# Final RMS norm and output of the last tile: 96 rows finished early, the last 32-token group normalised straight from PSUM

A Trainium2 kernel in raw Bass, reviewed for correctness before it was run.

## The reference

~~~python
import jax, jax.numpy as jnp
from jax import lax
import numpy as np
D_MODEL = 1024
BATCH = 1
SEQ = 256
DEPTH = 2
N_EVEN = (DEPTH + 1) // 2
N_ODD = DEPTH // 2
ROPE_THETA = 10000.0
NORM_EPS = 1e-6
MLA_HEADS = 8
MLA_Q_LORA = 384
MLA_KV_LORA = 256
MLA_NOPE = 64
MLA_ROPE = 32
MLA_V = 64
ATTN_Q_BLOCK = 128
MOBA_HEADS = 8
MOBA_HEAD_DIM = 64
MOBA_BLOCK = 256
MOBA_TOPK = 3
MOBA_Q_CHUNK = 32
MOBA_QKV = 3 * MOBA_HEADS * MOBA_HEAD_DIM
SPLIT_POINTS = (MLA_Q_LORA, MLA_Q_LORA + MLA_KV_LORA, MLA_Q_LORA + MLA_KV_LORA + MLA_ROPE)
D_IN_PROJ = MLA_Q_LORA + MLA_KV_LORA + MLA_ROPE + MOBA_QKV
D_MIX = MLA_HEADS * MLA_V + MOBA_HEADS * MOBA_HEAD_DIM
CONV_WIDTH = 31
PEER_HEADS = 8
PEER_N_KEYS = 128
PEER_N_EXPERTS = PEER_N_KEYS * PEER_N_KEYS
PEER_D_KEY = 256
PEER_D_HALF = PEER_D_KEY // 2
PEER_TOPK = 16
PEER_TOKEN_CHUNK = 128
kernel_name = "hybrid_mla_moba_conformer_peer"
def rms_norm(x, g):
    xf = x.astype(jnp.float32)
    y = xf * lax.rsqrt(jnp.mean(xf * xf, axis=-1, keepdims=True) + NORM_EPS)
    return (y * g.astype(jnp.float32)).astype(x.dtype)
def layer_norm(x, g, b):
    xf = x.astype(jnp.float32)
    mu = jnp.mean(xf, axis=-1, keepdims=True)
    var = jnp.mean(jnp.square(xf - mu), axis=-1, keepdims=True)
    y = (xf - mu) * lax.rsqrt(var + NORM_EPS)
    return (y * g.astype(jnp.float32) + b.astype(jnp.float32)).astype(x.dtype)
def rope_angles(positions, dim):
    inv = 1.0 / (ROPE_THETA ** (jnp.arange(0, dim, 2, dtype=jnp.float32) / dim))
    ang = positions.astype(jnp.float32)[..., None] * inv
    return jnp.cos(ang), jnp.sin(ang)
def apply_rope(x, cos, sin):
    d2 = x.shape[-1] // 2
    x1, x2 = x[..., :d2], x[..., d2:]
    c = cos[:, :, None, :].astype(x.dtype)
    s = sin[:, :, None, :].astype(x.dtype)
    return jnp.concatenate([x1 * c - x2 * s, x2 * c + x1 * s], axis=-1)
def causal_attention_swept(q, k, v, scale):
    B, S, H, dk = q.shape
    nq = S // ATTN_Q_BLOCK
    qb = q.reshape(B, nq, ATTN_Q_BLOCK, H, dk).transpose(1, 0, 2, 3, 4)
    kpos = jnp.arange(S)
    def one_block(args):
        i, qi = args
        s = jnp.einsum('bqhd,bkhd->bhqk', qi, k, preferred_element_type=jnp.float32) * scale
        qpos = i * ATTN_Q_BLOCK + jnp.arange(ATTN_Q_BLOCK)
        s = jnp.where(kpos[None, :] <= qpos[:, None], s, -jnp.inf)
        p = jax.nn.softmax(s, axis=-1).astype(v.dtype)
        return jnp.einsum('bhqk,bkhd->bqhd', p, v)
    o = lax.map(one_block, (jnp.arange(nq), qb))
    return o.transpose(1, 0, 2, 3, 4).reshape(B, S, H, v.shape[-1])
def moba_attention(q, k, v):
    B, S, H, d = q.shape
    nb = -(-S // MOBA_BLOCK)
    pad = nb * MOBA_BLOCK - S
    kp = jnp.pad(k, ((0, 0), (0, pad), (0, 0), (0, 0)))
    vp = jnp.pad(v, ((0, 0), (0, pad), (0, 0), (0, 0)))
    k_blocks = kp.reshape(B, nb, MOBA_BLOCK, H, d).transpose(0, 3, 1, 2, 4)
    v_blocks = vp.reshape(B, nb, MOBA_BLOCK, H, d).transpose(0, 3, 1, 2, 4)
    counts = jnp.minimum(MOBA_BLOCK, S - jnp.arange(nb) * MOBA_BLOCK).astype(jnp.float32)
    k_mean = (k_blocks.astype(jnp.float32).sum(axis=3) / counts[None, None, :, None]).astype(k.dtype)
    topk = min(MOBA_TOPK, nb)
    scale = d ** -0.5
    nc = S // MOBA_Q_CHUNK
    qc = q.reshape(B, nc, MOBA_Q_CHUNK, H, d).transpose(1, 0, 2, 3, 4)
    bidx = jnp.arange(B)[:, None, None, None]
    hidx = jnp.arange(H)[None, :, None, None]
    blk_ids = jnp.arange(nb)
    def one_chunk(args):
        c, qi = args
        qpos = c * MOBA_Q_CHUNK + jnp.arange(MOBA_Q_CHUNK)
        own = (c * MOBA_Q_CHUNK) // MOBA_BLOCK
        gate = jnp.einsum('bqhd,bhnd->bhqn', qi, k_mean, preferred_element_type=jnp.float32)
        gate = jnp.where(blk_ids < own, gate, -jnp.inf)
        _, sel = lax.top_k(gate, topk)
        slot_ok = jnp.arange(topk) < own
        kg = k_blocks[bidx, hidx, sel]
        vg = v_blocks[bidx, hidx, sel]
        s_sel = jnp.einsum('bqhd,bhqjkd->bhqjk', qi, kg, preferred_element_type=jnp.float32) * scale
        s_sel = jnp.where(slot_ok[None, None, None, :, None], s_sel, -jnp.inf)
        ko = lax.dynamic_slice_in_dim(k_blocks, own, 1, axis=2)[:, :, 0]
        vo = lax.dynamic_slice_in_dim(v_blocks, own, 1, axis=2)[:, :, 0]
        s_own = jnp.einsum('bqhd,bhkd->bhqk', qi, ko, preferred_element_type=jnp.float32) * scale
        kpos_own = own * MOBA_BLOCK + jnp.arange(MOBA_BLOCK)
        s_own = jnp.where(kpos_own[None, :] <= qpos[:, None], s_own, -jnp.inf)
        s_all = jnp.concatenate([s_sel.reshape(B, H, MOBA_Q_CHUNK, topk * MOBA_BLOCK), s_own], axis=-1)
        p = jax.nn.softmax(s_all, axis=-1).astype(v.dtype)
        p_sel = p[..., :topk * MOBA_BLOCK].reshape(B, H, MOBA_Q_CHUNK, topk, MOBA_BLOCK)
        p_own = p[..., topk * MOBA_BLOCK:]
        return (jnp.einsum('bhqjk,bhqjkd->bqhd', p_sel, vg)
                + jnp.einsum('bhqk,bhkd->bqhd', p_own, vo))
    o = lax.map(one_chunk, (jnp.arange(nc), qc))
    return o.transpose(1, 0, 2, 3, 4).reshape(B, S, H, d)
def hybrid_attention(hn, w_in, q_norm, w_uq, kv_norm, w_ukv, w_out, cos_r, sin_r, cos_m, sin_m):
    B, S, _ = hn.shape
    proj = hn @ w_in
    c_q, c_kv, k_rope, moba_qkv = jnp.split(proj, SPLIT_POINTS, axis=-1)
    q = (rms_norm(c_q, q_norm) @ w_uq).reshape(B, S, MLA_HEADS, MLA_NOPE + MLA_ROPE)
    q_nope, q_pe = q[..., :MLA_NOPE], q[..., MLA_NOPE:]
    q_pe = apply_rope(q_pe, cos_r, sin_r)
    kv = (rms_norm(c_kv, kv_norm) @ w_ukv).reshape(B, S, MLA_HEADS, MLA_NOPE + MLA_V)
    k_nope, v_mla = kv[..., :MLA_NOPE], kv[..., MLA_NOPE:]
    k_pe = apply_rope(k_rope[:, :, None, :], cos_r, sin_r)
    q_full = jnp.concatenate([q_nope, q_pe], axis=-1)
    k_full = jnp.concatenate([k_nope, jnp.broadcast_to(k_pe, (B, S, MLA_HEADS, MLA_ROPE))], axis=-1)
    o_mla = causal_attention_swept(q_full, k_full, v_mla, (MLA_NOPE + MLA_ROPE) ** -0.5)
    mq, mk, mv = jnp.split(moba_qkv, 3, axis=-1)
    mq = apply_rope(mq.reshape(B, S, MOBA_HEADS, MOBA_HEAD_DIM), cos_m, sin_m)
    mk = apply_rope(mk.reshape(B, S, MOBA_HEADS, MOBA_HEAD_DIM), cos_m, sin_m)
    mv = mv.reshape(B, S, MOBA_HEADS, MOBA_HEAD_DIM)
    o_moba = moba_attention(mq, mk, mv)
    o = jnp.concatenate([o_mla.reshape(B, S, MLA_HEADS * MLA_V),
                         o_moba.reshape(B, S, MOBA_HEADS * MOBA_HEAD_DIM)], axis=-1)
    return o @ w_out
def conformer_conv(hn, w_in, b_in, w_dw, b_dw, ln_g, ln_b, w_out, b_out):
    a = hn @ w_in + b_in
    u, gate = jnp.split(a, 2, axis=-1)
    u = u * jax.nn.sigmoid(gate)
    u = lax.conv_general_dilated(u, w_dw[:, None, :], window_strides=(1,),
                                 padding=((CONV_WIDTH - 1, 0),),
                                 dimension_numbers=('NWC', 'WIO', 'NWC'),
                                 feature_group_count=D_MODEL) + b_dw
    u = jax.nn.silu(layer_norm(u, ln_g, ln_b))
    return u @ w_out + b_out
def peer_ffn(hn, w_q, subkeys, u_tab, v_tab):
    B, S, D = hn.shape
    T = B * S
    xt = hn.reshape(T // PEER_TOKEN_CHUNK, PEER_TOKEN_CHUNK, D)
    def one_chunk(xc):
        q = (xc @ w_q).reshape(PEER_TOKEN_CHUNK, PEER_HEADS, 2, PEER_D_HALF)
        s = jnp.einsum('thcd,hcnd->thcn', q, subkeys, preferred_element_type=jnp.float32)
        s_top, i_top = lax.top_k(s, PEER_TOPK)
        cand = s_top[:, :, 0, :, None] + s_top[:, :, 1, None, :]
        cand_idx = i_top[:, :, 0, :, None] * PEER_N_KEYS + i_top[:, :, 1, None, :]
        best, pos = lax.top_k(cand.reshape(PEER_TOKEN_CHUNK, PEER_HEADS, PEER_TOPK * PEER_TOPK), PEER_TOPK)
        idx = jnp.take_along_axis(cand_idx.reshape(PEER_TOKEN_CHUNK, PEER_HEADS, PEER_TOPK * PEER_TOPK), pos, axis=-1)
        g = jax.nn.softmax(best, axis=-1)
        u = u_tab[idx]
        act = jax.nn.gelu(jnp.einsum('td,thkd->thk', xc, u), approximate=False)
        v = v_tab[idx]
        return jnp.einsum('thk,thkd->td', (g * act).astype(v_tab.dtype), v)
    return lax.map(one_chunk, xt).reshape(B, S, D)
def setup_inputs(seed: int = 0) -> dict:
    key = jax.random.key(seed)
    ks = jax.random.split(key, 24)
    f32 = jnp.float32
    def nrm(k, shape, scale):
        return jax.random.normal(k, shape, f32) * scale
    def gain(k, shape):
        return 1.0 + 0.02 * jax.random.normal(k, shape, f32)
    x = jax.random.normal(ks[0], (BATCH, SEQ, D_MODEL), f32)
    offset = jax.random.randint(ks[1], (BATCH, 1), 0, 4096, dtype=jnp.int32)
    positions = offset + jnp.arange(SEQ, dtype=jnp.int32)[None, :]
    return {
        "x": x,
        "positions": positions,
        "norm_mix": gain(ks[2], (DEPTH, D_MODEL)),
        "norm_ffn": gain(ks[3], (DEPTH, D_MODEL)),
        "norm_final": gain(ks[4], (D_MODEL,)),
        "attn_w_in": nrm(ks[5], (N_EVEN, D_MODEL, D_IN_PROJ), D_MODEL ** -0.5),
        "mla_q_norm": gain(ks[6], (N_EVEN, MLA_Q_LORA)),
        "mla_w_uq": nrm(ks[7], (N_EVEN, MLA_Q_LORA, MLA_HEADS * (MLA_NOPE + MLA_ROPE)), MLA_Q_LORA ** -0.5),
        "mla_kv_norm": gain(ks[8], (N_EVEN, MLA_KV_LORA)),
        "mla_w_ukv": nrm(ks[9], (N_EVEN, MLA_KV_LORA, MLA_HEADS * (MLA_NOPE + MLA_V)), MLA_KV_LORA ** -0.5),
        "attn_w_out": nrm(ks[10], (N_EVEN, D_MIX, D_MODEL), 0.5 * D_MIX ** -0.5),
        "conv_w_in": nrm(ks[11], (N_ODD, D_MODEL, 2 * D_MODEL), D_MODEL ** -0.5),
        "conv_b_in": nrm(ks[12], (N_ODD, 2 * D_MODEL), 0.01),
        "conv_w_dw": nrm(ks[13], (N_ODD, CONV_WIDTH, D_MODEL), CONV_WIDTH ** -0.5),
        "conv_b_dw": nrm(ks[14], (N_ODD, D_MODEL), 0.01),
        "conv_ln_g": gain(ks[15], (N_ODD, D_MODEL)),
        "conv_ln_b": nrm(ks[16], (N_ODD, D_MODEL), 0.01),
        "conv_w_out": nrm(ks[17], (N_ODD, D_MODEL, D_MODEL), 0.5 * D_MODEL ** -0.5),
        "conv_b_out": nrm(ks[18], (N_ODD, D_MODEL), 0.01),
        "peer_w_q": nrm(ks[19], (DEPTH, D_MODEL, PEER_HEADS * PEER_D_KEY), D_MODEL ** -0.5),
        "peer_subkeys": nrm(ks[20], (DEPTH, PEER_HEADS, 2, PEER_N_KEYS, PEER_D_HALF), PEER_D_HALF ** -0.5),
        "peer_u": nrm(ks[21], (DEPTH, PEER_N_EXPERTS, D_MODEL), D_MODEL ** -0.5),
        "peer_v": nrm(ks[22], (DEPTH, PEER_N_EXPERTS, D_MODEL), 0.5 * PEER_HEADS ** -0.5),
    }
def reference(x, positions, norm_mix, norm_ffn, norm_final, attn_w_in, mla_q_norm, mla_w_uq,
              mla_kv_norm, mla_w_ukv, attn_w_out, conv_w_in, conv_b_in, conv_w_dw, conv_b_dw,
              conv_ln_g, conv_ln_b, conv_w_out, conv_b_out, peer_w_q, peer_subkeys, peer_u, peer_v):
    cos_r, sin_r = rope_angles(positions, MLA_ROPE)
    cos_m, sin_m = rope_angles(positions, MOBA_HEAD_DIM)
    h = x
    for layer in range(DEPTH):
        hn = rms_norm(h, norm_mix[layer])
        i = layer // 2
        if layer % 2 == 0:
            mix = hybrid_attention(hn, attn_w_in[i], mla_q_norm[i], mla_w_uq[i], mla_kv_norm[i],
                                   mla_w_ukv[i], attn_w_out[i], cos_r, sin_r, cos_m, sin_m)
        else:
            mix = conformer_conv(hn, conv_w_in[i], conv_b_in[i], conv_w_dw[i], conv_b_dw[i],
                                 conv_ln_g[i], conv_ln_b[i], conv_w_out[i], conv_b_out[i])
        h = h + mix
        h = h + peer_ffn(rms_norm(h, norm_ffn[layer]), peer_w_q[layer], peer_subkeys[layer],
                         peer_u[layer], peer_v[layer])
    return rms_norm(h, norm_final)
_drawn_inputs = setup_inputs
def setup_inputs(seed=0):
    import zlib
    import numpy as np
    out = dict(_drawn_inputs(seed))
    spreads = {}
    factors = {'norm_mix': 4.478,
     'norm_ffn': 12.89,
     'norm_final': 8.263,
     'mla_q_norm': 8.0,
     'mla_kv_norm': 8.0,
     'conv_b_in': 35.354,
     'conv_b_dw': 25.738,
     'conv_ln_g': 27.892,
     'conv_ln_b': 54.053,
     'conv_b_out': 20.115}
    for name, (base, spread) in spreads.items():
        noise = np.random.default_rng([zlib.crc32(name.encode()), seed]).standard_normal(out[name].shape)
        drawn = base * np.exp(spread * noise) if base else spread * noise
        out[name] = __import__('jax').numpy.asarray(drawn.astype(out[name].dtype))
    for name, factor in factors.items():
        out[name] = (out[name] * factor).astype(out[name].dtype)
    return out
~~~

## The kernel before

This version passed the check below.

Parts that the change does not touch are left out, as marked.

~~~python
from contextlib import ExitStack
import numpy as np
import concourse.bass as bass
from concourse import mybir
P = 128
SEQ, D = 256, 1024
TILES = SEQ // P
KD = D // P
LAYERS = 2
EPS = 1e-6
THETA = 10000.0
HEADS = 8
Q_LORA, KV_LORA, NOPE, ROPE, VD = 384, 256, 64, 32, 64
QK = NOPE + ROPE
HD = 64
MOBA = HEADS * HD
OFF_KV, OFF_ROPE = Q_LORA, Q_LORA + KV_LORA
OFF_MQ = OFF_ROPE + ROPE
OFF_MK, OFF_MV = OFF_MQ + MOBA, OFF_MQ + 2 * MOBA
D_IN = OFF_MQ + 3 * MOBA
NQ = HEADS * QK
TAPS = 31
KEYS, TOPK, HALF = 128, 16, 128
EXPERTS = KEYS * KEYS
NF = ROPE // 2 + HD // 2
PHASES = LAYERS * TILES
CHUNK = 512
PROJ_CHUNKS = [(n, min(CHUNK, D_IN - n)) for n in range(0, D_IN, CHUNK)]
ATTN_HEADS = 2 * HEADS
QT = 32
QUAD = P // QT
GROUPS = P // QT
PER_GROUP = HEADS // QUAD
ROUNDS = GROUPS * PER_GROUP
GROUP_SLOTS = PER_GROUP * TOPK
SLOTS = GROUPS * GROUP_SLOTS
ALL_SLOTS = PHASES * SLOTS
RING = 7
WTS = 4
DQ = D // QUAD
C_MIX = 0
C_BIN = C_MIX + LAYERS * KD
C_BDW = C_BIN + 2 * KD
C_LNG = C_BDW + KD
C_LNB = C_LNG + KD
C_QN = C_LNB + KD
C_KVN = C_QN + Q_LORA // P
C_TAPS = C_KVN + KV_LORA // P
COLS = C_TAPS + KD * TAPS
K_ID, K_IOTA = 0, P
K_INV = K_IOTA + TOPK
K_ID32 = K_INV + NF
KCOLS = K_ID32 + QT
N_PROJ, N_NORM = 2 + len(PROJ_CHUNKS), 4
N_ROW = 2
J_C, J_U, J_KV, J_QT, J_KT, J_MQT, J_MKT, J_HEAD = 0, 2, 4, 6, 8, 10, 11, 12
J_OT = J_HEAD + 3 * ATTN_HEADS
PAIRS = ATTN_HEADS // 2
J_OT2 = J_HEAD + 3 * PAIRS
J_W = J_OT2 + 2
N_MIX = J_W + 2
J_GLU, J_ACC, J_Z, J_CW = 2, 2 + KD, 4 + KD, 6 + KD
N_CONV = J_CW + 2
SECOND = 3000
PROJ_AT = [0, SECOND]
OUT_AT = SECOND + 6
N_MOBA = 2
MIX_AT = [N_PROJ, N_PROJ + J_OT - N_MOBA + N_NORM - N_ROW + 2]
HEAD_AT = [MIX_AT[0] + J_HEAD - N_MOBA, MIX_AT[1] + J_HEAD]
MOBA_AT = [SECOND + 3, MIX_AT[1] + J_MQT]
NORM_AT = [MIX_AT[0] + J_OT - N_MOBA - N_ROW, MIX_AT[1] + N_MIX]
PROJ_JOB = [[2, 3, 4, 5, 6], [SECOND + 2, NORM_AT[0] + N_NORM, OUT_AT + KD, NORM_AT[0] + N_NORM + 1, SECOND + 5]]
WIN_AT = [3, 1, 0, 2]
CONV_AT = [NORM_AT[1] + N_NORM, NORM_AT[1] + 2 * N_NORM + N_CONV]
NORM_AT += [CONV_AT[0] + N_CONV, CONV_AT[1] + N_CONV]
NORM_AT.append(NORM_AT[PHASES - 1] + N_NORM)
BANKS = 3
PEER = 6000
Q_BANK, T_BANK, S_BANK = PEER, PEER + 1000, PEER + 2000
Q_TURN0, T_TURN0, S_TURN0 = 5, 5, 5
EARLY_Q, EARLY_T, EARLY_S = Q_BANK + Q_TURN0, T_BANK + T_TURN0, S_BANK + S_TURN0
TAPS_JOB = [EARLY_Q + 1 + t + (t + 2) * HEADS for t in range(TILES)]
# ... lines 83 to 96 left out
HEAD_ORDER = [(4, 5, 6, 7, 0, 1, 2, 3), (2, 3, 0, 1, 4, 5, 6, 7), (0, 1, 2, 3, 4, 5, 6, 7), (7, 0, 1, 2, 3, 4, 5, 6)]
STAYED, PART_STAYED, LAST_STAYED = HEADS, HEADS + 1, (PHASES - 1) * HEADS
# ... lines 99 to 110 left out
HEAD_W = KD * 2 * HALF + 2 * KEYS
HEAD_A, HEAD_K = KD // 2 * 2 * HALF, KD * 2 * HALF
STAYED_K = 6
OUT_HEADS = [2, 4, 6, 8, 10, 12, 14]
PAIR_HEADS = [(0, 1), (2, 3), (4, 5), (6, 7), (8, 10), (9, 11), (12, 14), (13, 15)]
PAIR_SLOT = [34 + 6 * q for q in range(PAIRS)]
GLU_ORDER = [0, 1, 2, 6, 7, 5, 3, 4]
GLU_SLOT = [6 + 4 * i for i in range(KD)]
TAPS_FROM, TAPS_TO = 21, 78
DVE_TAPS = [(c, k) for some in ((0, 1, 2), (3, 4)) for k in range(TAPS) for c in some]
PE_TAPS = [(c, k) for c in (6, 7, 5) for k in range(TAPS)]
PE_TAPS_FROM, PE_TAPS_TO = 29, 75
DIAGS = 4
REP_SLOTS = {1: 24, 2: 40, 3: 70}
NORM_SLOT = [94, 95, 95]
FINAL_SLOT = 82
def dve_taps(s):
    m = TAPS_TO - TAPS_FROM
    return DVE_TAPS[(s - TAPS_FROM) * len(DVE_TAPS) // m:(s - TAPS_FROM + 1) * len(DVE_TAPS) // m] if TAPS_FROM <= s < TAPS_TO else []
def pe_taps(s):
    m = PE_TAPS_TO - PE_TAPS_FROM
    return range((s - PE_TAPS_FROM) * len(PE_TAPS) // m, (s - PE_TAPS_FROM + 1) * len(PE_TAPS) // m) if PE_TAPS_FROM <= s < PE_TAPS_TO else ()
def rest_slot(h):
    return 5 + 3 * (h - QUAD)
def streamed(H):
    return PART_STAYED < H < LAST_STAYED
def head_slot(p, h):
    return NORM_SLOT[p - 1] + 3 + 4 * h
def build(nc, x_in, pos_in, cols_in, const_in, mask_in, w_in, w_uq, w_ukv, w_out, c_in, c_out, c_bout,
          heads_in, gains_in, table, out):
    f32, bf16, i32, u32 = mybir.dt.float32, mybir.dt.bfloat16, mybir.dt.int32, mybir.dt.uint32
    ALU, ACT, AX = mybir.AluOpType, mybir.ActivationFunctionType, mybir.AxisListType
    ctx = ExitStack()
    with ctx:
        def sb(name, words, dt=f32):
            return ctx.enter_context(nc.sbuf_tensor(name, [P, words], dt))
        def sem(name):
            return ctx.enter_context(nc.semaphore(name))
# ... lines 149 to 161 left out
        ring = sb("ring", RING * 2 * D + ROUNDS * 2 * KEYS)
        def xt(t):
            return x[:, t * D:(t + 1) * D]
        def row(b):
            return ring[:, b * 2 * D:(b + 1) * 2 * D]
        def scores_of(r, part_=slice(0, P)):
            return ring[part_, RING * 2 * D + r * 2 * KEYS:RING * 2 * D + (r + 1) * 2 * KEYS]
        xn = xns[:, 0:D]
# ... lines 170 to 246 left out
        early_q = [[head[:, i * W2:(i + 1) * W2] for i in range(KD // 2)],
                   [xnr[0][:, 0:W2], xnr[0][:, W2:2 * W2], vmla[1][:, 0:W2], proj[1][:, CHUNK:2 * CHUNK]],
                   [row(6)[:, i * W2:(i + 1) * W2] for i in range(KD // 2)],
                   [ring[:, RING * 2 * D + i * W2:RING * 2 * D + (i + 1) * W2] for i in range(KD // 2)]]
        o_, pp_, left = part["o"], part["pp"], proj[0]
        room_a = [left[:, 0:W2], left[:, W2:2 * W2], left[:, 2 * W2:3 * W2], o_[:, 0:W2]]
        room_b = [pp_[:, 0:W2], pp_[:, W2:2 * W2], part["qT"][:, 0:W2], part["qT"][:, W2:2 * W2]]
        room_d = [kT[:, 0:4, P:SEQ], kT[:, 4:8, P:SEQ], mkT[:, :, P:SEQ], mqT]
        keys_a, keys_b, keys_c = o_[:, W2:W2 + 2 * KEYS], o_[:, W2 + 2 * KEYS:W2 + 4 * KEYS], head[:, HEAD_K:HEAD_W]
        first_q = [room_a, room_b, early_q[0], room_d, room_a, room_b, early_q[0], room_a]
        first_keys = [keys_a, keys_b, keys_c, vmla[1][:, 0:2 * KEYS], keys_a, keys_b, keys_c, keys_a]
        def first_w(H, k):
            piece = first_q[H][k // 2]
            if H == 3:
                return piece[:, k % 2 * 2:(k % 2 + 1) * 2, :].rearrange("p a b -> p (a b)") if k >= 6 else piece[:, k % 2 * 2:(k % 2 + 1) * 2, :]
            return piece[:, k % 2 * 2 * HALF:(k % 2 + 1) * 2 * HALF]
        early_keys = [head[:, HEAD_K:HEAD_W], gident[:, 0:2 * KEYS], proj[1][:, 3 * CHUNK:3 * CHUNK + 2 * KEYS],
                      proj[1][:, 3 * CHUNK + 2 * KEYS:4 * CHUNK]]
        ypsum = ctx.enter_context(nc.psum_tensor("ypsum", [P, D], f32))
        qpsum = ctx.enter_context(nc.psum_tensor("qpsum", [P, CHUNK], f32))
        tpsum = ctx.enter_context(nc.psum_tensor("tpsum", [P, CHUNK], f32))
        spsum = ctx.enter_context(nc.psum_tensor("spsum", [P, CHUNK], f32))
        banks = [ctx.enter_context(nc.psum_tensor(f"bank{b}", [P, CHUNK], f32)) for b in range(BANKS)]
        banks += [qpsum, tpsum, spsum]
        def y_of(G, j):
            return ypsum[j * QT:(j + 1) * QT, G % 2 * CHUNK:G % 2 * CHUNK + DQ]
        ident_in, consts_in = sem("ident_in"), sem("consts_in")
        early_in = sem("early_in")
        first_in = [sem(f"first_in{H}") for H in range(HEADS)]
        x_loaded = [sem(f"x_loaded{t}") for t in range(TILES)]
        win_in = [sem(f"win_in{n}") for n in range(len(PROJ_CHUNKS))]
        uq_in, ukv_in, wout_in = sem("uq_in"), sem("ukv_in"), sem("wout_in")
        head_a_in, head_b_in, keys_in, kept_in = sem("head_a_in"), sem("head_b_in"), sem("keys_in"), sem("kept_in")
        gain_in = sem("gain_in")
        cin_in = [sem(f"cin_in{j}") for j in range(4)]
        cout_a_in, cout_b_in, cbias_in = sem("cout_a_in"), sem("cout_b_in"), sem("cbias_in")
        out_sent = sem("out_sent")
        bank_full = [sem(f"bank_full{b}") for b in range(2 * BANKS)]
        bank_free = [sem(f"bank_free{b}") for b in range(2 * BANKS)]
        dve_step, act_step = sem("dve_step"), sem("act_step")
        rnorm_ready, hn_ready, xn_ready, ones_ready = sem("rnorm_ready"), sem("hn_ready"), sem("xn_ready"), sem("ones_ready")
        cn_ready, rope_ready, qpe_ready = sem("cn_ready"), sem("rope_ready"), sem("qpe_ready")
        max_ready, out_ready = sem("max_ready"), sem("out_ready")
        o_ready, x_mixed = sem("o_ready"), sem("x_mixed")
        tap_ready, tap_used = sem("tap_ready"), sem("tap_used")
        sig_ready, acc_ready, z_ready = sem("sig_ready"), sem("acc_ready"), sem("z_ready")
        head_taken, cout_taken = sem("head_taken"), sem("cout_taken")
        routed = sem("routed")
        best_ready, exp_ready, gates_ready = sem("best_ready"), sem("exp_ready"), sem("gates_ready")
        dot_ready, wts_ready = sem("dot_ready"), sem("wts_ready")
        ring_free, settled = sem("ring_free"), sem("settled")
        row_in = [sem(f"row_in{b}") for b in range(RING)]
        y_taken, final_ready, id_ready = sem("y_taken"), sem("final_ready"), sem("id_ready")
        def full(eng, j):
            eng.wait_ge(bank_full[bank_no(j)], turn_no(j) + 1)
        def emptied(eng, j):
            eng.wait_ge(bank_free[bank_no(j)], turn_no(j) + 1)
        def bank_of(eng, j):
            if turn_no(j):
                eng.wait_ge(bank_free[bank_no(j)], turn_no(j))
            return banks[bank_no(j)]
        def held(eng, signal, count):
            if count > 0:
                eng.wait_ge(signal, count)
        def settle(eng):
            eng.sem_inc(settled, 1)
        class Own:
            def __init__(self, eng, signal):
                self.eng, self.sem, self.n = eng, signal, 0
            def did(self, ins):
                ins.then_inc(self.sem, 1)
                self.n += 1
            def wait(self, back=0):
                self.eng.wait_ge(self.sem, self.n - back)
            def then(self, ins):
                self.did(ins)
                self.wait()
# ... lines 324 to 327 left out
        def _(sp):
            sp.dma_start(ident[:, :], const_in[:, K_ID:K_ID + P]).then_inc(ident_in, 16)
            sp.dma_start(xt(0), x_in[0:P, :]).then_inc(x_loaded[0], 16)
            sp.dma_start(cols[:, :], cols_in[:, :]).then_inc(ident_in, 16)
            for c, (n, w) in enumerate(PROJ_CHUNKS):
                sp.dma_start(win_[c].rearrange("p k n -> p (k n)"), w_in[:, n * KD:(n + w) * KD]).then_inc(win_in[c], 16)
                if c == 0:
                    sp.dma_start(xt(1), x_in[P:SEQ, :]).then_inc(x_loaded[1], 16)
            sp.dma_start(part["uq"], w_uq[:, :]).then_inc(uq_in, 16)
            sp.dma_start(part["ukv"], w_ukv[:, :]).then_inc(ukv_in, 16)
            sp.dma_start(part["wout"], w_out[:, :]).then_inc(wout_in, 16)
            def load_gain(p):
                n = min(p // TILES, LAYERS)
                if p == 0:
                    sp.dma_start(xn, gains_in[n:n + 1, :].to_broadcast([P, D])).then_inc(gain_in, 16)
                else:
                    sp.dma_start(xn[0:1, :], gains_in[n:n + 1, :]).then_inc(gain_in, 16)
            def load_early(s, i):
                at_ = s * HEAD_W + i * W2
                sp.dma_start(early_q[s][i], heads_in[0][:, at_:at_ + W2]).then_inc(early_in, 16)
            def load_early_keys(s):
                sp.dma_start(early_keys[s], heads_in[0][:, s * HEAD_W + HEAD_K:(s + 1) * HEAD_W]).then_inc(early_in, 16)
# ... lines 350 to 358 left out
            def load_piece(H, from_, to, signal):
                at_ = head_no(H) * HEAD_W
                sp.dma_start(head[:, from_:to], heads_in[H // (TILES * HEADS)][:, at_ + from_:at_ + to]).then_inc(signal, 16)
            def load_head_a(H):
                sp.wait_ge(head_taken, H - PART_STAYED)
# ... lines 364 to 374 left out
            def load_conv_out(n):
# ... lines 376 to 378 left out
                if n:
                    sp.wait_ge(cout_taken, 2 * n - 1)
                sp.dma_start(part["cout"][:, 0:m], c_out[:, at_:at_ + m]).then_inc(cout_a_in, 16)
                if n:
                    full(sp, CONV_AT[n - 1] + J_CW)
                sp.dma_start(part["cout"][:, m:2 * m], c_out[:, at_ + m:at_ + 2 * m]).then_inc(cout_b_in, 16)
            def load_conv_bias(t):
                full(sp, CONV_AT[t] + J_ACC)
# ... lines 387 to 429 left out
            for p in range(PHASES):
# ... lines 431 to 437 left out
                if p == 0:
                    n = KD * 2 * 256
                    sp.wait_ge(x_mixed, TILES)
                    for j in range(3):
                        sp.dma_start(part["cin"][:, j * n:(j + 1) * n], c_in[:, j * n:(j + 1) * n]).then_inc(cin_in[j], 16)
                    load_conv_out(0)
                    load_head_a(PART_STAYED + 1)
                    load_head_b(PART_STAYED)
                    load_keys(PART_STAYED)
                    load_head_b(PART_STAYED + 1)
                    sp.dma_start(part["cin"][:, 3 * n:4 * n], c_in[:, 3 * n:4 * n]).then_inc(cin_in[3], 16)
                    load_keys(PART_STAYED + 1)
                if p in (1, 2):
                    load_conv_bias(p - 1)
                    load_conv_out(p)
                if p < 2:
                    for H in range((p + 1) * HEADS + (3 if p == 0 else 1), min((p + 2) * HEADS + 1, LAST_STAYED)):
                        load_head(H)
            for t in range(TILES):
                sp.wait_ge(final_ready, 2 * (t + 1))
                sp.dma_start(out[t * P:(t + 1) * P, :], xt(t)).then_inc(out_sent, 16)
            sp.wait_ge(out_sent, 16 * TILES)
        @block.gpsimd
        def _(pool):
            pool.sem_inc(ring_free, RING)
            for n in range(ALL_SLOTS):
                R, k = divmod(n, TOPK)
                b = n % RING
                if k == 0:
                    pool.wait_ge(routed, R + 1)
                if n < RING:
                    c = WIN_AT.index(n // 2)
                    if n % 2 == 0:
                        full(pool, PROJ_JOB[1][c])
                pool.wait_ge(ring_free, n + 1)
                settle(pool)
                pool.indirect_dma_start(
# ... lines 475 to 477 left out
        def _(pe):
            def mm(o_, l, r, start, stop, **kw):
                return nc.tensor.matmul(o_, l, r, start=start, stop=stop, **kw)
            def transposes(j, srcs, rows_=P):
                bank = bank_of(pe, j)
                for i, s in enumerate(srcs):
# ... lines 484 to 532 left out
            def latents(t):
                J = MIX_AT[t]
# ... lines 535 to 561 left out
            def scores(t, a):
# ... lines 563 to 573 left out
                else:
                    b, s = (a - HEADS) // 2, HD * (a % 2)
                    l, r = mqT[s:s + HD, b, :], mkT[s:s + HD, b, 0:W]
                mm(bank[:, 0:W], l, r, False, True).then_inc(bank_full[bank_no(j)], 1)
            def turn_weights(t, a):
                j = HEAD_AT[t] + 3 * a
# ... lines 580 to 651 left out
            def conv_out(t, i, half):
# ... lines 653 to 662 left out
                else:
                    pe.wait_ge(cbias_in, 16 * (t + 1))
                    mm(bank[:, :], ones[0:1, :], cbias[0:1, n:n + CHUNK], False, True).then_inc(bank_full[bank_no(j)], 1)
            def beside_attention(s):
                if s == 0:
# ... lines 668 to 722 left out
            def gains(p):
                pe.wait_ge(gain_in, 16 * (p + 1))
                for half in range(2):
                    j = NORM_AT[p] + half
                    bank = bank_of(pe, j)
                    mm(bank[:, :], ones[0:1, :], xn[0:1, half * CHUNK:(half + 1) * CHUNK], True, True).then_inc(bank_full[bank_no(j)], 1)
            def turn_input(p):
                if p == 0:
# ... lines 731 to 741 left out
            def early_heads():
                bank = bank_of(pe, EARLY_Q)
                pe.wait_ge(early_in, 16 * QUAD * (KD // 2 + 1))
                for k in range(KD):
                    for s in range(QUAD):
# ... lines 747 to 806 left out
            def add_slot(n):
# ... lines 808 to 810 left out
                for j in range(QUAD):
                    last = mm(y_of(G, j), w, row(b)[:, D + j * DQ:D + (j + 1) * DQ], False, n % GROUP_SLOTS == GROUP_SLOTS - 1,
                              skip_group_check=True)
                last.then_inc(ring_free, 1)
            def heads_at(H, a):
                p, h = divmod(H, HEADS)
# ... lines 817 to 870 left out
            head_turn(1)
            for n in range(ALL_SLOTS):
                p, s = divmod(n, SLOTS)
                if n % GROUP_SLOTS == 0:
                    seed(n // GROUP_SLOTS)
                add_slot(n)
                if p:
                    beside_heads(p, s + SLOTS)
                if p == 0:
                    beside_attention(s)
                if p in (1, 2):
                    beside_conv(p - 1, s)
                for g, at_ in REP_SLOTS.items():
                    if s == at_:
                        replicate(p * GROUPS + g)
                if p + 1 < PHASES:
                    beside_heads(p + 1, s)
                elif s == FINAL_SLOT - 2:
                    gains(PHASES)
        @block.scalar
        def _(act):
            own = Own(act, act_step)
            def run(out_, in_, func=ACT.Copy, **kw):
                return nc.scalar.activation(out_, in_, func, **kw)
            def free(j, ins):
                ins.then_inc(bank_free[bank_no(j)], 1)
            def take(j, out_, n=CHUNK, rows_=P, **kw):
                full(act, j)
                free(j, run(out_, banks[bank_no(j)][0:rows_, 0:n], **kw))
            def take_scaled(j, dst, k0, count, col):
                full(act, j)
                for i in range(count):
                    last = run(dst[:, k0 + i, :], banks[bank_no(j)][:, i * P:(i + 1) * P], scale=cols[:, col + i:col + i + 1])
                free(j, last)
            def turn_rows(t):
                for i in range(2):
                    take_scaled(PROJ_AT[t] + i, hTs[t], 4 * i, 4, C_MIX + 4 * i)
            def project(t, c):
                n, w = PROJ_CHUNKS[c]
                act.wait_ge(rnorm_ready, t + 1)
                take(PROJ_JOB[t][c], proj[t][:, n:n + w], w, scale=rnorm[:, t:t + 1])
            def output_block(k):
                take(OUT_AT + k, hT_[:, k, :], P)
            def latents(t):
                J = MIX_AT[t]
                if t:
                    act.wait_ge(x_mixed, t)
                take_scaled(J + J_C, cTs[t], 0, 3, C_QN)
                take_scaled(J + J_C + 1, cTs[t], 3, 2, C_KVN)
# ... lines 920 to 922 left out
            def keys_values(t, i):
# ... lines 924 to 927 left out
                else:
                    take(j, vmla[t])
            def turned_keys(j, dst, rows_):
                full(act, j)
                free(j, run(dst, banks[bank_no(j)][0:rows_, :].rearrange("p (h t) -> p h t", h=4)))
# ... lines 933 to 943 left out
            def exponentials(t, a):
                j, W = HEAD_AT[t] + 3 * a, (t + 1) * P
                act.wait_ge(max_ready, t * ATTN_HEADS + a + 1)
                if a >= 2:
                    emptied(act, j - 5)
                free(j, run(pb[a % 2][:, 0:W], banks[bank_no(j)][:, 0:W], ACT.Exp,
                            bias=nmax[:, a % 2:a % 2 + 1], accum_out=rows[:, a:a + 1]))
            def exponentials2(q):
                j = HEAD_AT[1] + 3 * q
                act.wait_ge(max_ready, ATTN_HEADS + q + 1)
                if q:
                    full(act, j - 2)
# ... lines 956 to 962 left out
            def glu(t, i):
# ... lines 964 to 967 left out
                own.then(run(sig[i % 2], banks[bank_no(j)][:, P:2 * P], ACT.Tanh, scale=0.5,
                             bias=cols[:, C_BIN + KD + c:C_BIN + KD + c + 1]))
                run(sig[i % 2], sig[i % 2], scale=0.5, bias=0.5).then_inc(sig_ready, 1)
            def tap_diagonal(t, i):
                c, k = PE_TAPS[i]
                if i >= DIAGS:
                    act.wait_ge(tap_used, t * (len(PE_TAPS) - 1) + i - DIAGS + 1)
                at_ = C_TAPS + c * TAPS + k
                run(diag[i % DIAGS], ident[:, :], scale=cols[:, at_:at_ + 1]).then_inc(tap_ready, 1)
            def take_taps(t):
                j = TAPS_JOB[t]
# ... lines 979 to 1024 left out
            def beside_conv(t, s):
                J = CONV_AT[t]
# ... lines 1027 to 1062 left out
            def peer_exp(R):
                act.wait_ge(best_ready, R + 1)
                held(act, gates_ready, 2 * R)
                run(e_g[:, :], best[:, :], ACT.Exp, bias=nbest[:, 0:1], accum_out=e_sum[:, 0:1]).then_inc(exp_ready, 1)
            def weigh_slot(n):
                R, k = divmod(n, TOPK)
                act.wait_ge(dot_ready, n + 1)
                own.then(run(gel[:, k:k + 1], dot[:, k:k + 1], ACT.Gelu))
                if k == 0:
                    act.wait_ge(gates_ready, 2 * R + 1)
                if k == TOPK // 2:
                    act.wait_ge(gates_ready, 2 * R + 2)
                if n >= WTS:
                    act.wait_ge(ring_free, RING + n - WTS + 1)
                run(wts[:, n % WTS * QT:(n % WTS + 1) * QT], gident[:, k * QT:(k + 1) * QT], scale=gel[:, k:k + 1]).then_inc(wts_ready, 1)
            def take_group(G):
                g, t = G % GROUPS, G // GROUPS % TILES
                act.wait_ge(ring_free, RING + min((G + 1) * GROUP_SLOTS + 1, ALL_SLOTS))
                for j in range(QUAD):
                    last = run(xt(t)[g * QT:(g + 1) * QT, j * DQ:(j + 1) * DQ], y_of(G, j))
                last.then_inc(y_taken, 1)
            def heads_at(H, a):
                p, h = divmod(H, HEADS)
# ... lines 1086 to 1098 left out
            for dst, src in ((posi[:, :], pos_in[:, :]), (inv[:, :], const_in[:, K_INV:K_INV + NF]), (eq[:, 0:SEQ], mask_in[:, :]),
                             (iota16[:, :], const_in[:, K_IOTA:K_IOTA + TOPK]), (ident32[:, :], const_in[:, K_ID32:K_ID32 + QT])):
                act.dma_start(dst, src).then_inc(consts_in, 16)
            act.wait_ge(ident_in, 2 * 16)
            turn_rows(0)
            project(0, 0)
            turn_rows(1)
            project(0, 1)
            act.wait_ge(id_ready, 2)
            run(trig[:, :], trig[:, :], ACT.Sin).then_inc(id_ready, 1)
            first_use(ACT.Exp)
            for c in range(2, len(PROJ_CHUNKS)):
# ... lines 1111 to 1142 left out
            for n in range(ALL_SLOTS):
                p, s = divmod(n, SLOTS)
                R, k = divmod(n, TOPK)
                weigh_slot(n)
                if k == 8 and R + 1 < PHASES * ROUNDS:
                    peer_exp(R + 1)
                if n % GROUP_SLOTS == 1 and n > GROUP_SLOTS:
                    take_group(n // GROUP_SLOTS - 1)
                if p:
                    beside_heads(p, s + SLOTS)
                if p == 0:
                    beside_attention(s)
                if p in (1, 2):
                    beside_conv(p - 1, s)
                for g, at_ in REP_SLOTS.items():
                    if s == at_ + 2:
                        replicate(p * GROUPS + g)
                if p + 1 < PHASES:
                    beside_heads(p + 1, s)
            take_group(PHASES * GROUPS - 1)
        @block.vector
        def _(dve):
            own = Own(dve, dve_step)
            V = nc.vector
            def free(j, ins):
                ins.then_inc(bank_free[bank_no(j)], 1)
            BIG = float(2 ** 26)
            def power(big, w, y, tmp):
                yi, vi = y.bitcast(i32), big.bitcast(i32)
                own.then(V.tensor_scalar(smalli[:, 0:w], vi, 1, None, ALU.logical_shift_right))
                own.then(V.tensor_scalar(yi, smalli[:, 0:w], -1.0, float(0x5f3759df - 2 ** 31), ALU.mult, ALU.add))
                for three in (3.0, 12.0, 768.0):
                    for i in range(w):
                        own.did(V.scalar_tensor_tensor(out=tmp[:, i:i + 1], in0=y[:, i:i + 1], scalar=big[:, i:i + 1], in1=y[:, i:i + 1],
                                                       op0=ALU.mult, op1=ALU.mult))
                    own.wait()
                    own.then(V.scalar_tensor_tensor(out=y, in0=tmp, scalar=-three, in1=y, op0=ALU.add, op1=ALU.mult))
            def mean_square(src, n, c, to=junk):
                own.then(V.tensor_tensor_reduce(out=to[:, 0:n], in0=src, in1=src, scale=BIG / n, scalar=EPS * BIG,
                                                op0=ALU.mult, op1=ALU.add, accum_out=small[:, c:c + 1]))
            def rms(src, n):
                mean_square(src, n, 0)
                power(small[:, 0:1], 1, small[:, 2:3], small[:, 4:5])
                return small[:, 2:3]
            def project(t):
                dve.wait_ge(x_loaded[t], 16)
                mean_square(xt(t), D, 0, o)
                power(small[:, 0:1], 1, small[:, 2:3], small[:, 4:5])
                V.tensor_copy(rnorm[:, t:t + 1], small[:, 2:3]).then_inc(rnorm_ready, 1)
            def rotate(src, heads, half, t, f0):
                c = trig[:, t * 2 * NF + f0:t * 2 * NF + f0 + half].unsqueeze(1).to_broadcast([P, heads, half])
# ... lines 1194 to 1277 left out
            def conv_norm_in(t):
                dve.wait_ge(y_taken, (t + 1) * GROUPS)
                r = rms(xt(t), D)
                V.tensor_scalar(v, xt(t), r, None, ALU.mult).then_inc(hn_ready, 1)
                if t == 0:
                    own.did(V.memset(uT[:, :, 0:TAPS - 1], 0.0))
# ... lines 1284 to 1303 left out
            def conv_norm(t):
                J = CONV_AT[t]
# ... lines 1306 to 1311 left out
                power(small[:, 0:1], 1, small[:, 2:3], small[:, 4:5])
                V.tensor_scalar(v, v, small[:, 12:13], small[:, 2:3], ALU.subtract, ALU.mult).then_inc(z_ready, 1)
            def conv_out(t, i):
                j = CONV_AT[t] + J_CW + i
# ... lines 1316 to 1320 left out
            def route(R, part_):
# ... lines 1322 to 1361 left out
                if part_ == 3:
# ... lines 1363 to 1365 left out
                    own.did(V.max_index(pos[:, 8:16], best[:, 8:16], sc))
                    V.tensor_scalar(nbest[:, :], best[:, 0:1], -1.0, None, ALU.mult).then_inc(best_ready, 1)
                    own.wait()
                    own.did(V.tensor_scalar(pos2[:, 0:TOPK], pos[:, :], 4, None, ALU.logical_shift_right))
# ... lines 1370 to 1377 left out
                if part_ == 5:
                    V.scalar_tensor_tensor(out=idx[R % 2][:, :], in0=sel[:, 0:TOPK], scalar=float(KEYS),
                                           in1=sel[:, TOPK:2 * TOPK], op0=ALU.mult, op1=ALU.add).then_inc(routed, 1)
            def gates(R, half):
                if half == 0:
# ... lines 1383 to 1387 left out
                V.scalar_tensor_tensor(
                    out=gident[:, half * m * QT:(half + 1) * m * QT].rearrange("p (k t) -> p k t", k=m),
                    in0=ident32[:, :].unsqueeze(1).to_broadcast([P, m, QT]), scalar=e_inv[:, 0:1],
                    in1=e_g[:, half * m:(half + 1) * m].unsqueeze(2).to_broadcast([P, m, QT]),
                    op0=ALU.mult, op1=ALU.mult).then_inc(gates_ready, 1)
            def dots(n):
                G, b, k = n // GROUP_SLOTS, n % RING, n % TOPK
                if n % GROUP_SLOTS == 0:
                    for j in rep_jobs(G):
                        emptied(dve, j)
                dve.wait_ge(row_in[b], 16 * (n // RING + 1))
                u = row(b)[:, 0:D]
                V.tensor_tensor_reduce(out=u, in0=xnr[G % 2], in1=u, scale=1.0, scalar=0.0,
                                       op0=ALU.mult, op1=ALU.add, accum_out=dot[:, k:k + 1]).then_inc(dot_ready, 1)
            def peer_start(p):
                r = rms(xt(p % TILES), D)
                if p == 0:
                    dve.wait_ge(gain_in, 16)
                    V.scalar_tensor_tensor(out=xn, in0=xt(0), scalar=r, in1=xn, op0=ALU.mult, op1=ALU.mult).then_inc(xn_ready, 1)
                for half in range(2 if p else 0):
                    j, at_ = NORM_AT[p] + half, slice(half * CHUNK, (half + 1) * CHUNK)
# ... lines 1409 to 1411 left out
            ROUTE_AT = {4: (0,), 5: (1,), 6: (2,), 7: (3,), 8: (4, 5)}
# ... lines 1413 to 1434 left out
                if s == 2:
                    conv_norm_in(t)
                for i, S in enumerate(GLU_SLOT):
                    if s == S + 6:
                        glu(t, i)
                for c, k in dve_taps(s):
                    tap(t, c, k)
                if s == TAPS_TO:
                    taps_done()
                if s == TAPS_TO + 4:
                    conv_norm(t)
                if s == 89:
                    conv_out(t, 0)
                if s == 94:
                    conv_out(t, 1)
            def final(t):
                dve.wait_ge(y_taken, PHASES * GROUPS - (TILES - 1 - t) * GROUPS)
                r = rms(xt(t), D)
                for half in range(2):
                    j, xs = NORM_AT[PHASES] + half, xt(t)[:, half * CHUNK:(half + 1) * CHUNK]
                    full(dve, j)
                    V.scalar_tensor_tensor(out=xs, in0=xs, scalar=r, in1=banks[bank_no(j)][:, :], op0=ALU.mult, op1=ALU.mult)\
                     .then_inc(final_ready, 1)
            project(0)
            project(1)
            V.memset(ones[:, :], 1.0).then_inc(ones_ready, 1)
            dve.wait_ge(ident_in, 2 * 16)
            own.did(V.tensor_scalar(cols[:, C_BIN + KD:C_BIN + 2 * KD], cols[:, C_BIN + KD:C_BIN + 2 * KD], 0.5, None, ALU.mult))
            dve.wait_ge(consts_in, 5 * 16)
            own.did(V.tensor_copy(mask16[:, :], eq[:, 0:SEQ]))
            own.wait()
            V.tensor_copy(ident16[:, :], ident[:, :]).then_inc(id_ready, 1)
            own.did(V.tensor_copy(rep[:, :].rearrange("p (g s t) -> p g s t", g=GROUPS, s=QUAD),
                                  ident[:, :].rearrange("p (g t) -> p g t", g=GROUPS).unsqueeze(2).to_broadcast([P, GROUPS, QUAD, QT])))
            own.then(V.tensor_copy(posf[:, :], posi[:, :]))
            C1 = 6.28125
            C2 = float(np.float32(np.int32(np.float64(2 * np.pi - C1) * 2 ** 20) / 2 ** 20))
            C3 = float(np.float32(2 * np.pi - C1 - C2))
            magic = 12582912.0
            turns, ang = eq[:, 256:256 + 2 * NF], eq[:, 384:384 + 2 * NF]
            for t in range(TILES):
                for c in range(2):
                    own.did(V.tensor_scalar(ang[:, c * NF:(c + 1) * NF], inv[:, :], posf[:, t:t + 1], None, ALU.mult))
# ... lines 1478 to 1500 left out
            dve.wait_ge(out_ready, 1)
            V.tensor_tensor(xt(0), xt(0), ypsum[:, :], ALU.add).then_inc(x_mixed, 1)
            dve.wait_ge(x_mixed, 1)
            peer_start(0)
# ... lines 1505 to 1508 left out
            for n in range(ALL_SLOTS):
                p, s = divmod(n, SLOTS)
                R, k = divmod(n, TOPK)
                dots(n)
                if R + 1 < PHASES * ROUNDS:
                    for part_ in ROUTE_AT.get(k, ()):
                        route(R + 1, part_)
                    if k == 10:
                        gates(R + 1, 0)
                if R and k == 1:
                    gates(R, 1)
                if p == 0:
                    beside_attention(s)
                if p in (1, 2):
                    beside_conv(p - 1, s)
                if p + 1 < PHASES and s == NORM_SLOT[p]:
                    peer_start(p + 1)
                if p == PHASES - 1 and s == FINAL_SLOT:
                    final(0)
            final(1)
def kernel(**inputs):
    import concourse.bacc as bacc
    from concourse.bass_utils import run_bass_kernel_spmd
    a = {k: np.asarray(v) for k, v in inputs.items()}
    def rows(w):
        return w.reshape(-1, P, w.shape[1]).transpose(1, 0, 2).reshape(P, -1)
    def split(w):
        return np.ascontiguousarray(w.reshape(-1, P).T)
    taps = a["conv_w_dw"][0].reshape(TAPS, KD, P).transpose(2, 1, 0).reshape(P, KD * TAPS)
    cols = np.concatenate([split(a["norm_mix"]), split(a["conv_b_in"]), split(a["conv_b_dw"]), split(a["conv_ln_g"]),
                           split(a["conv_ln_b"]), split(a["mla_q_norm"]), split(a["mla_kv_norm"]), taps], axis=1)
    f = np.float32
    inv = np.concatenate([f(1.0) / (f(THETA) ** (np.arange(0, d, 2, dtype=f) / f(d))) for d in (ROPE, HD)])
    const = np.concatenate([np.eye(P, dtype=f), np.tile(np.arange(TOPK, dtype=f), (P, 1)), np.tile(inv.astype(f), (P, 1)),
                            np.tile(np.eye(QT, dtype=f), (QUAD, 1))], axis=1)
# ... lines 1544 to 1562 left out
    args = [nc.dram_tensor(f"{k}_dram", v.shape, mybir.dt.from_np(v.dtype), kind="ExternalInput").ap() for k, v in arrays.items()]
    out = nc.dram_tensor("out_dram", (SEQ, D), mybir.dt.float32, kind="ExternalOutput").ap()
# ... lines 1565 to 1568 left out
~~~

## The change

The change shortens the kernel's tail. The first 96 rows of the second tile get their final norm at slot 100 of the last phase, while the last expert group is still accumulating. The last group is never copied into `x`. ScalarE squares and sums it in its quartered PSUM layout, one matmul adds the four partial sums of each token, and VectorE scales it with a matching quartered gain. Four DMAs on two queues then store it.

~~~diff
--- before.py
+++ after.py
@@ -122,9 +122,9 @@
 PE_TAPS_FROM, PE_TAPS_TO = 29, 75
 DIAGS = 4
 REP_SLOTS = {1: 24, 2: 40, 3: 70}
 NORM_SLOT = [94, 95, 95]
-FINAL_SLOT = 82
+FINAL_SLOT, FINAL_ROWS_SLOT = 82, 100
 def dve_taps(s):
     m = TAPS_TO - TAPS_FROM
     return DVE_TAPS[(s - TAPS_FROM) * len(DVE_TAPS) // m:(s - TAPS_FROM + 1) * len(DVE_TAPS) // m] if TAPS_FROM <= s < TAPS_TO else []
 def pe_taps(s):
@@ -261,8 +261,10 @@
                 return piece[:, k % 2 * 2:(k % 2 + 1) * 2, :].rearrange("p a b -> p (a b)") if k >= 6 else piece[:, k % 2 * 2:(k % 2 + 1) * 2, :]
             return piece[:, k % 2 * 2 * HALF:(k % 2 + 1) * 2 * HALF]
         early_keys = [head[:, HEAD_K:HEAD_W], gident[:, 0:2 * KEYS], proj[1][:, 3 * CHUNK:3 * CHUNK + 2 * KEYS],
                       proj[1][:, 3 * CHUNK + 2 * KEYS:4 * CHUNK]]
+        quarter_gain, same_row, last_rows = xns[:, 0:DQ], rep[:, 0:P], hT[:, 0:DQ]
+        squares, square_sum = hT[:, DQ:2 * DQ], hT[:, 2 * DQ:2 * DQ + 1]
         ypsum = ctx.enter_context(nc.psum_tensor("ypsum", [P, D], f32))
         qpsum = ctx.enter_context(nc.psum_tensor("qpsum", [P, CHUNK], f32))
         tpsum = ctx.enter_context(nc.psum_tensor("tpsum", [P, CHUNK], f32))
         spsum = ctx.enter_context(nc.psum_tensor("spsum", [P, CHUNK], f32))
@@ -295,8 +297,9 @@
         best_ready, exp_ready, gates_ready = sem("best_ready"), sem("exp_ready"), sem("gates_ready")
         dot_ready, wts_ready = sem("dot_ready"), sem("wts_ready")
         ring_free, settled = sem("ring_free"), sem("settled")
         row_in = [sem(f"row_in{b}") for b in range(RING)]
+        same_ready, squares_ready, sums_ready, last_ready = sem("same_ready"), sem("squares_ready"), sem("sums_ready"), sem("last_ready")
         y_taken, final_ready, id_ready = sem("y_taken"), sem("final_ready"), sem("id_ready")
         def full(eng, j):
             eng.wait_ge(bank_full[bank_no(j)], turn_no(j) + 1)
         def emptied(eng, j):
@@ -452,12 +455,17 @@
                     load_conv_out(p)
                 if p < 2:
                     for H in range((p + 1) * HEADS + (3 if p == 0 else 1), min((p + 2) * HEADS + 1, LAST_STAYED)):
                         load_head(H)
-            for t in range(TILES):
-                sp.wait_ge(final_ready, 2 * (t + 1))
-                sp.dma_start(out[t * P:(t + 1) * P, :], xt(t)).then_inc(out_sent, 16)
-            sp.wait_ge(out_sent, 16 * TILES)
+            last = (TILES * GROUPS - 1) * QT
+            sp.wait_ge(final_ready, 2)
+            sp.dma_start(out[0:P, :], xt(0)).then_inc(out_sent, 16)
+            sp.wait_ge(final_ready, 4)
+            sp.dma_start(out[P:last, :], xt(1)[0:last - P, :]).then_inc(out_sent, 16)
+            sp.wait_ge(last_ready, 1)
+            for j in range(2):
+                sp.dma_start(out[last:SEQ, j * DQ:(j + 1) * DQ], last_rows[j * QT:(j + 1) * QT, :]).then_inc(out_sent, 16)
+            sp.wait_ge(out_sent, 6 * 16)
         @block.gpsimd
         def _(pool):
             pool.sem_inc(ring_free, RING)
             for n in range(ALL_SLOTS):
@@ -886,8 +894,11 @@
                 if p + 1 < PHASES:
                     beside_heads(p + 1, s)
                 elif s == FINAL_SLOT - 2:
                     gains(PHASES)
+            pe.wait_ge(same_ready, 1)
+            pe.wait_ge(squares_ready, 1)
+            mm(tpsum[:, 0:1], same_row, square_sum, True, True).then_inc(sums_ready, 1)
         @block.scalar
         def _(act):
             own = Own(act, act_step)
             def run(out_, in_, func=ACT.Copy, **kw):
@@ -1158,9 +1169,13 @@
                     if s == at_ + 2:
                         replicate(p * GROUPS + g)
                 if p + 1 < PHASES:
                     beside_heads(p + 1, s)
-            take_group(PHASES * GROUPS - 1)
+            act.wait_ge(ring_free, RING + ALL_SLOTS)
+            run(squares, ypsum[:, CHUNK:CHUNK + DQ], ACT.Square, accum_out=square_sum).then_inc(squares_ready, 1)
+            act.wait_ge(last_ready, 1)
+            for j in range(2, QUAD):
+                act.dma_start(out[SEQ - QT:SEQ, j * DQ:(j + 1) * DQ], last_rows[j * QT:(j + 1) * QT, :]).then_inc(out_sent, 16)
         @block.vector
         def _(dve):
             own = Own(dve, dve_step)
             V = nc.vector
@@ -1446,16 +1461,32 @@
                 if s == 89:
                     conv_out(t, 0)
                 if s == 94:
                     conv_out(t, 1)
-            def final(t):
-                dve.wait_ge(y_taken, PHASES * GROUPS - (TILES - 1 - t) * GROUPS)
-                r = rms(xt(t), D)
+            def final(t, rows_):
+                dve.wait_ge(y_taken, PHASES * GROUPS - (TILES - 1 - t) * GROUPS - (P - rows_) // QT)
+                xs = xt(t)[0:rows_, :]
+                own.then(V.tensor_tensor_reduce(out=part["uT"][0:rows_, 0:D], in0=xs, in1=xs, scale=BIG / D, scalar=EPS * BIG,
+                                                op0=ALU.mult, op1=ALU.add, accum_out=small[0:rows_, 0:1]))
+                power(small[:, 0:1], 1, small[:, 2:3], small[:, 4:5])
                 for half in range(2):
-                    j, xs = NORM_AT[PHASES] + half, xt(t)[:, half * CHUNK:(half + 1) * CHUNK]
+                    j, at_ = NORM_AT[PHASES] + half, slice(half * CHUNK, (half + 1) * CHUNK)
                     full(dve, j)
-                    V.scalar_tensor_tensor(out=xs, in0=xs, scalar=r, in1=banks[bank_no(j)][:, :], op0=ALU.mult, op1=ALU.mult)\
-                     .then_inc(final_ready, 1)
+                    V.scalar_tensor_tensor(out=xs[:, at_], in0=xs[:, at_], scalar=small[0:rows_, 2:3], in1=banks[bank_no(j)][0:rows_, :],
+                                           op0=ALU.mult, op1=ALU.mult).then_inc(final_ready, 1)
+            def spread_weights():
+                for j in range(QUAD):
+                    bank = banks[bank_no(NORM_AT[PHASES] + j // 2)]
+                    own.did(V.tensor_copy(quarter_gain[j * QT:(j + 1) * QT, :], bank[j * QT:(j + 1) * QT, j % 2 * DQ:(j % 2 + 1) * DQ]))
+                dve.wait_ge(y_taken, PHASES * GROUPS - 1)
+                V.tensor_copy(same_row.rearrange("p (s t) -> p s t", s=QUAD), ident32[:, :].unsqueeze(1).to_broadcast([P, QUAD, QT]))\
+                 .then_inc(same_ready, 1)
+            def last_group():
+                dve.wait_ge(sums_ready, 1)
+                own.then(V.tensor_scalar(small[:, 0:1], tpsum[:, 0:1], BIG / D, EPS * BIG, ALU.mult, ALU.add))
+                power(small[:, 0:1], 1, small[:, 2:3], small[:, 4:5])
+                V.scalar_tensor_tensor(out=last_rows, in0=ypsum[:, CHUNK:CHUNK + DQ], scalar=small[:, 2:3], in1=quarter_gain,
+                                       op0=ALU.mult, op1=ALU.mult).then_inc(last_ready, 1)
             project(0)
             project(1)
             V.memset(ones[:, :], 1.0).then_inc(ones_ready, 1)
             dve.wait_ge(ident_in, 2 * 16)
@@ -1523,10 +1554,14 @@
                     beside_conv(p - 1, s)
                 if p + 1 < PHASES and s == NORM_SLOT[p]:
                     peer_start(p + 1)
                 if p == PHASES - 1 and s == FINAL_SLOT:
-                    final(0)
-            final(1)
+                    final(0, P)
+                if p == PHASES - 1 and s == FINAL_ROWS_SLOT:
+                    final(1, P - QT)
+                if p == PHASES - 1 and s == FINAL_ROWS_SLOT + 2:
+                    spread_weights()
+            last_group()
 def kernel(**inputs):
     import concourse.bacc as bacc
     from concourse.bass_utils import run_bass_kernel_spmd
     a = {k: np.asarray(v) for k, v in inputs.items()}
~~~

## The check

The check is the build for the chip, then a run in the instruction-level simulator with its race detector on. The run must end, and the outputs must be finite and agree with the reference within bounds. The ways it can end:

A. it passes
B. a data race: two accesses to the same memory (SBUF, PSUM or DRAM) that nothing orders, a PSUM bank conflict among them
C. a semaphore race: a wait that different increments can meet, or an increment or clear that is not ordered with a wait and can change what the wait sees
D. deadlock or hang: instructions wait on each other for ever, whether the build finds the cycle, the simulator stops, or the run times out
E. NaN or inf turns up in an output or on the way
F. wrong values: finite, but they differ from the reference by more than the check allows
G. a read of memory that was never written or still holds another tile's data, or an access out of bounds
H. the build refuses the kernel: no space, an operand or instruction that the hardware rules do not allow, or a check of the builder such as low-precision accumulation
I. the chip stops the program with an error

## The review, before the run

Constants: four phases of 128 slots, 512 slots in all. The last group is G = 15, so `y_of(15, j)` is partitions 32j..32j+31, columns 512..767. That matches `ypsum[:, CHUNK:CHUNK + DQ]`.

**Early rows, `final(1, P - QT)`.**
- The wait is `y_taken` ≥ 16 − 0 − 1 = 15. `take_group(14)` gives the fifteenth increment, at n = 481 (slot 97).
- That call first waits for `ring_free` ≥ RING + 481, so PE has finished `add_slot(480)` and with it `seed(15)`. Even if the seed reads all 128 rows of `xt(1)`, the in-place write to rows 0..95 comes later.
- DVE blocks only on work that needs dots it has already issued, so there is no cycle.
- `final(0, P)` still waits for 12, as before.
- With 96 rows, `power` also runs on old values of `small` in rows 96..127. They are already written and the result is not used.

**Scratch.** `part["uT"]` replaces `junk`. The convolution ends in phase 2, and its taps ran beside routing, so `uT` should not overlap routing scratch. Eight blocks of 286 columns would cover the 1024 needed. Slot 100 is k = 4, so this norm falls between `route(31, 0)` and `route(31, 1)`. The earlier norms, which also use `small`, sat outside k = 4..8. The routing lines in view use `pos`, `pos2`, `best`, `sel` and `sc`, not `small`.

**Gain, `quarter_gain = xns[:, 0:DQ]`.** DVE has passed `full(dve, j)` for both halves. On PE the gain matmuls follow `replicate(15)` (slot 70), so every PE read of `xn` is over. Quarter j reads half j // 2 at offset (j % 2)·256, the correct gain columns. No later job takes those banks.

**`same_row = rep[:, 0:P]`.** It is overwritten only after `y_taken` ≥ 15, which is after `replicate(15)` and `seed(15)`. `ident32` holds four stacked 32×32 identities, so entry [p, m] is 1 when p % 32 == m % 32. The matmul therefore sums the four quarters of a token and repeats the sum on its four partitions.

**`hT` as scratch.** ACT writes columns 256..512 after `ring_free` ≥ RING + 512, which is reached exactly: 7 + 512. DVE writes columns 0..255 after `sums_ready`. The last head's PE reads of `hT` lie near the end of phase 2.

**PSUM.** PE finishes accumulating before Square, Square finishes before the sum matmul, and DVE reads `ypsum` after `sums_ready`. ACT and DVE never meet in that bank. `tpsum` was last read by ACT's `replicate(15)` at slot 72, long before. The sum matmul uses start=True, as the Trainium skill's PSUM page advises for the first matmul of an accumulation chain. The last `scalar_tensor_tensor` has one PSUM tensor input, within the limit on that page.

**Same-engine order.** The four gain copies use `own.did`. The first `own.then` in `last_group` waits for the whole count, so the gain has landed before its use. The statistics and `power` also wait.

**Counts.**
- `final_ready`: 2 + 2, waited at 2 and 4.
- `same_ready`, `squares_ready`, `sums_ready`, `last_ready`: one increment each, waited at 1.
- `out_sent`: SP issues 2 + 2 DMAs and ACT 2, so 96, waited at 6·16. Only the full total is waited on, so sharing it across queues is unambiguous.
- `y_taken` now stops at 15. The visible waits need at most 15, and a seed reusing a `ypsum` half should need at most 14.

**Output.** Rows 0..127, 128..223, and 224..255 in four column quarters are disjoint and cover the result. Store j reads `last_rows[j*QT:(j+1)*QT]` into columns 256j onward, consistent with `y_of`.

**Numerics.** `take_group` is a plain copy, so the residual is already in PSUM. `BIG / D` and `EPS * BIG` reproduce `mean_square`. `accum_out` on an activation is used the same way in `peer_exp`.

**Least trust.** The reuse of `hT`, `rep`, `xns` and `part["uT"]`, whose declarations are left out, together with the slot-100 norm between two routing parts. Visible use suggests fp32 two-dimensional storage, and the ordering holds for every visible use.

Chances: A 86%, B 4%, C 1%, D 2%, E 1%, F 3%, G 1%, H 2%, I 0%.

Forecast: A.

## The result

The version passed the check. It also gave the right result on a Trainium2 chip.

## Which parts matter

Each of these was run through the same check:

- the change without its part at lines 1162 to 1162 (from `take_group(PHASES * GROUPS - 1)`) of the kernel before: deadlocked ("DeadlockException: Deadlock detected! / simulate(): machine quiescent with 19 timeline(s) still parked — deadlock: /   core 0 I-15906: parked on SemWait { wait: SyncWait { sync_type: semaphore, id: 183, ant_name: Some("sums_ready"), wait_mode: sem_ge_imm, wait_value: Some(1), wait_reg: None }, receive_overhead_ns: 7 }")
- the change without its part at lines 1450 to 1528 (from `def final(t):`) of the kernel before: deadlocked ("DeadlockException: Deadlock detected! / simulate(): machine quiescent with 15 timeline(s) still parked — deadlock: /   core 0 I-11616: parked on SemWait { wait: SyncWait { sync_type: semaphore, id: 184, ant_name: Some("last_ready"), wait_mode: sem_ge_imm, wait_value: Some(1), wait_reg: None }, receive_overhead_ns: 4 }")

## Why

**The early rows.** With `GROUP_SLOTS` = 32, `take_group(14)` runs at n = 481, which is slot 97 of the last phase, and gives the fifteenth `y_taken`. `final(1, P - QT)` waits for 16 − 0 − 1 = 15.

At slot 100 VectorE has already issued `dots(484)`, so everything ACT and PE need for that increment is behind it. At slot 96 it would not be. ACT reaches `take_group(14)` only after `weigh_slot(481)`, which waits for `dot_ready` at 482, and VectorE gives that increment at the next slot. `FINAL_ROWS_SLOT = 96` would therefore hang (not run).

**The count of `y_taken`.** The last group no longer calls `take_group`, so `y_taken` ends at 15. The run without the VectorE part, with the old consumer back, deadlocked.
- By the code, VectorE's old `final(1)` waits for 16, which never comes, and it has no `last_ready` increment at all.
- ACT comes after its Square to `act.wait_ge(last_ready, 1)`.
- SP stands earlier, at `final_ready` 4, with only `final(0)`'s two increments given.

The `last_ready` wait in the message is thus most likely ACT's.

**The chain at the end.** ACT squares after `act.wait_ge(ring_free, RING + ALL_SLOTS)`, which is 7 + 512, the exact total. PE multiplies after `same_ready` and `squares_ready`, and VectorE goes on after `sums_ready`.

The run without the ACT part confirms the middle link. PE, past its slot loop, waits for `squares_ready`, which nobody raises. VectorE, in `last_group`, waits for PE's `sums_ready`, the wait named in the message.

The same chain keeps engines off one PSUM bank. PE has finished with `ypsum` before ACT reads it, and ACT has finished before VectorE does. VectorE reads `tpsum` only after the matmul that wrote it. Dropping the `sums_ready` wait would let VectorE read both too soon (not run).

**Reused storage.** `same_row` overwrites part of `rep`. The wait `dve.wait_ge(y_taken, PHASES * GROUPS - 1)` follows `take_group(14)`. That call waits for `add_slot(480)`, which PE issues after `seed(15)` and after the last `replicate`. Without the wait, nothing visible in `spread_weights` would tie the overwrite to PE's reads. The earlier wait in `final` would still cover it, because it comes first on the same engine with the same count.

`quarter_gain` overwrites the gain row in `xns`. VectorE had already passed `full(dve, j)` for both gain matmuls, so PE had read the row.

**Layout and numbers.** Group 15 is odd, so its results lie in `ypsum[:, CHUNK:CHUNK + DQ]`, with quarter j on partitions 32j to 32j+31. `same_row` has a one where p % 32 equals m % 32. One matmul therefore sums the four quarters of a token and leaves the sum on all four partitions.

Quarter j takes its gain from half `j // 2` at offset `j % 2 * DQ`. `BIG / D` and `EPS * BIG` are the constants of `mean_square`. The matmul has `start=True`, so old contents of `tpsum` are not added. With `start=False` the result would depend on the bank's bits.

**Stores.** SP sends rows 0..127, 128..223 and two quarters, and ACT sends two quarters. That is six DMAs against `6 * 16`.

**What is not settled.** Both runs show only that neither ACT's part nor VectorE's part of the change can be left out alone. Neither tests a single wait, the scratch choices or the arithmetic; those rest on the pass and on the visible code. Declarations of `hT`, `rep`, `xns` and `part["uT"]`, and the body of `seed`, lie in lines left out.

## On a chip

A simulator pass, race detector included, is not a run on the chip; the Trainium skill's PSUM page says a collision on the chip ends in an error status and can give wrong data. Here the chip run gave the right result, by the result above. How many chip runs there were is not shown.

## The review in hindsight

The forecast was right. The deciding steps were the counts: fifteen `y_taken` increments against a wait of 15, `ring_free` "reached exactly: 7 + 512", and six DMAs against `6*16`, together with the chain from Square to matmul to scaling. The two runs with a part left out agree with that reading of the handshakes.

One step was thinner than the rest: "DVE blocks only on work that needs dots it has already issued, so there is no cycle." It is true, but was stated without the margin. Placing `weigh_slot(481)` before `take_group(14)` in ACT's code shows that slot 97 is the earliest slot at which this wait can be met and that slot 100 leaves three to spare. That is the number a later retuning of `FINAL_ROWS_SLOT` would need.

## What to carry to other kernels

When a tail step is taken off one engine and given to others, recount every semaphore the old step raised and every wait on it: here, leaving out ACT's part or VectorE's part of the change ended in a deadlock each time. When blocking work is moved into an in-order slot loop, find the last instruction the wait depends on and check that the blocked engine has already issued everything needed by that instruction and by those before it on its own engine. When PSUM is read in place instead of copied out, the chain of waits must also keep the engines apart on that bank, as the Trainium skill's PSUM page requires.
